# A change to a kernel

A Trainium2 kernel in raw Bass. Each change is traced through the code before it is run; then its result is given, and at the end why.

## The inputs

From the reference program:

~~~python
D_MODEL = 1024
BATCH = 1
SEQ = 1024
DEPTH = 1
DEC_BATCH = 1
DEC_SEQ = 64
PAST_LEN = 512
CHUNK = 64
EPS = 1e-6
SSD_HEADS = 8
SSD_HEAD_DIM = 64
SSD_INNER = SSD_HEADS * SSD_HEAD_DIM
SSD_GROUPS = 2
SSD_STATE = 64
CONV_W = 4
CONV_CH = SSD_INNER + 2 * SSD_GROUPS * SSD_STATE
FOX_HEADS = 4
FOX_HEAD_DIM = 64
FOX_INNER = FOX_HEADS * FOX_HEAD_DIM
FOX_BLOCK = 128
MLP_GROUPS = 4
MLP_GROUP_DIM = 64
MLP_INNER = MLP_GROUPS * MLP_GROUP_DIM
MLP_CHUNK = 128
D_MIX = SSD_INNER + FOX_INNER + MLP_INNER
PROJ_SIZES = (SSD_INNER, CONV_CH, SSD_HEADS, FOX_INNER, FOX_INNER, FOX_INNER, FOX_HEADS, MLP_INNER, MLP_INNER)
D_PROJ = SSD_INNER + CONV_CH + SSD_HEADS + 3 * FOX_INNER + FOX_HEADS + 2 * MLP_INNER
PEER_HEADS = 8
PEER_KEYS = 128
PEER_EXPERTS = PEER_KEYS * PEER_KEYS
PEER_D_KEY = 256
PEER_TOPK = 16
PEER_BLOCK = 256
kernel_name = "hymba_ssd_fox_chunkmlp_peer_stream_step"
~~~

The reference program's inputs, by name, type and shape:

~~~text
x_prompt: float32 [1, 1024, 1024]
x_sample: float32 [1, 64, 1024]
c_prompt: float32 [1, 1024]
c_sample: float32 [1, 1024]
cache_fox_k: float32 [1, 1, 512, 4, 64]
cache_fox_v: float32 [1, 1, 512, 4, 64]
cache_fox_logf: float32 [1, 1, 512, 4]
state_ssm: float32 [1, 1, 8, 64, 64]
state_conv: float32 [1, 1, 3, 768]
norm1_g: float32 [1, 1024]
norm2_g: float32 [1, 1024]
w_ada: float32 [1, 1024, 6144]
b_ada: float32 [1, 6144]
w_in: float32 [1, 1024, 2572]
conv_w: float32 [1, 4, 768]
conv_b: float32 [1, 768]
dt_bias: float32 [1, 8]
a_log: float32 [1, 8]
d_skip: float32 [1, 8]
ssd_norm_g: float32 [1, 512]
q_norm_g: float32 [1, 64]
k_norm_g: float32 [1, 64]
fgate_b: float32 [1, 4]
w_s: float32 [1, 4, 128, 128]
b_s: float32 [1, 4, 128]
w_out: float32 [1, 1024, 1024]
peer_wq: float32 [1, 1024, 2048]
peer_keys: float32 [1, 8, 2, 128, 128]
peer_u: float32 [1, 16384, 1024]
peer_v: float32 [1, 16384, 1024]
~~~

## The kernel

This version passes the check below. Parts that the changes do not touch are left out, as marked.

~~~python
from contextlib import ExitStack
import concourse.bass as bass
from concourse import mybir
F32 = mybir.dt.float32
U32 = mybir.dt.uint32
ALU = mybir.AluOpType
ACT = mybir.ActivationFunctionType
X = mybir.AxisListType.X
P = 128
DM = 1024
KD = DM // P
SEQ, TS, PAST = 1024, 64, 512
NT = SEQ // P
NPAST = PAST // P
EPS = 1e-6
H, HD, G, NS = 8, 64, 2, 64
SI = H * HD
NB = 6
FH, FD = 4, 64
CB = 6 * KD
GONE = -1e30
AUG = 97
PH, PK, TK = 8, 128, 16
NSLOT = PH * TK
RING = 8
BATCH = 2
C_XBC, C_Z, C_QK, C_UM, C_VFD = 0, 768, 1280, 1792, 2304
DPROJ = 2572
N_VFD = 268
S_BIAS, S_SIGN, S_ALOG, S_DSKIP, S_GSSD, S_GQ, S_GK, S_BS = 0, 12, 24, 32, 40, 552, 616, 680
class Chain:
    def __init__(self, eng, sem):
        self.eng, self.sem, self.base, self.n = eng, sem, 0, 0
    def __call__(self, ins):
        ins.then_inc(self.sem, 1)
        self.n += 1
        self.eng.wait_ge(self.sem, self.base + self.n)
    def loop(self, i, per, first):
        self.base, self.n = i * per + first, 0
class Steps:
    def __init__(self, eng, sem):
        self.eng, self.sem, self.n = eng, sem, 0
    def mark(self, ins):
        ins.then_inc(self.sem, 1)
        self.n += 1
    def after(self):
        self.eng.wait_ge(self.sem, self.n)
def prev(eng, sem, value):
    if not isinstance(value, int) or value > 0:
        eng.wait_ge(sem, value)
def build(nc, a, o):
    with ExitStack() as ctx:
        sems = {}
        def sb(name, shape, dt=F32):
            return ctx.enter_context(nc.sbuf_tensor(name, shape, dt))
        def sem(name):
            if name not in sems:
                sems[name] = ctx.enter_context(nc.semaphore(name))
            return sems[name]
        bank = [ctx.enter_context(nc.psum_tensor(f"bank{i}", [P, 512], F32)) for i in range(8)]
        xmid = nc.dram_tensor("xmid", [SEQ + P, DM], F32).ap()
        ident, ones, upto, after = (sb(n, [P, P]) for n in ("ident", "ones", "upto", "after"))
        maskq = sb("maskq", [P, P])
        small = sb("small", [P, 684])
        modc = sb("modc", [P, CB, 2])
        gain1, gain2 = sb("gain1", [P, KD, 2]), sb("gain2", [P, KD, 2])
        badac, n1c, n2c = sb("badac", [P, CB]), sb("n1c", [P, KD]), sb("n2c", [P, KD])
        sel = sb("sel", [P, 2])
        aneg = sb("aneg", [P, H])
        s_const, s_smallin, s_silc, s_mod, s_init = (sem(n) for n in ("consts", "small_in", "silu_c", "mod", "init"))
        dchain, achain, pchain = sem("dve_chain"), sem("act_chain"), sem("pool_chain")
        N_KEYS = 2 * PH * PK
        shared = sb("shared", [P, KD * DPROJ])
        wqT = shared[:, 0:2 * PH * DM].rearrange("p (a n) -> p a n", n=DM)
        keysT = shared[:, 2 * PH * DM:2 * PH * DM + N_KEYS]
        PA = ExitStack()
        def sa(name, shape, dt=F32):
            return PA.enter_context(nc.sbuf_tensor(name, shape, dt))
        with PA:
            win = shared[:, :].rearrange("p (k n) -> p k n", k=KD)
            wout = sa("wout", [P, KD, DM])
            wada = wout[:, :, :].rearrange("p k (b n) -> p b k n", b=2)
            kh = sa("kh", [P, FH, SEQ])
            vh = sa("vh", [P, NT, FH, FD + 1])
            g1row = sa("g1row", [P, 2, DM])
            wsT, bsT = sa("wsT", [P, 4, P]), sa("bsT", [P, 4])
            cwc, cbc = sa("cwc", [P, NB, 4]), sa("cbc", [P, NB])
            xt = sa("xt", [P, DM])
            xn = sa("xn", [P, DM])
            hT = sa("hT", [P, KD, P])
            silc = hT[:, :, 0:32]
            xbc = sa("xbc", [P, NB, P + 3])
            xc = sa("xc", [P, NB, P])
            zs = sa("zs", [P, SI])
            um = sa("um", [P, 512])
            xtok = sa("xtok", [P, 640])
            sq = um
            mod_row = (xtok[:, 0:512], um[:, :])
            qa, ka = sa("qa", [P, FH, AUG]), sa("ka", [P, FH, AUG])
            kc, qT = sa("kc", [P, FH, P]), sa("qT", [P, FH, P])
            vt = sa("vt", [P, FH, FD + 1])
            E = sa("E", [P, H * P])
            cbm = sa("cbm", [P, G, P])
            xdt = sa("xdt", [P, SI])
            xde = sa("xde", [P, SI])
            st = sa("st", [P, SI])
            y, y2 = xdt, xde
            pT = sa("pT", [P, 9, P])
            segr = pT[:, 0:H, :].rearrange("p h n -> p (h n)")
            mixT = pT[:, 0:H, :]
            pT2, pown = E[:, :].rearrange("p (j n) -> p j n", n=P), sa("pown", [P, P])
            cen = um[:, 256:512]
            vn = sa("vn", [P, 256])
# ... lines 114 to 125 left out
            FIRST = lambda n: isinstance(n, int) and n == 0
            T_OF = lambda n: TS if FIRST(n) else P
            HIST = lambda n: n - 1 if n else NPAST
            HB = lambda n: (HIST(n) + 3) // 4
            HIST_BEFORE = lambda n: sum(FH * HB(m) for m in range(n))
            KEYS_BEFORE = lambda n: sum(FH * (HB(m) + 1) for m in range(n))
            KEY_BANK = lambda n, h, c: 5 + h % 3 if HB(n) == 0 else 6 - c if HB(n) == 1 else 5 + (c + 1) % 3
            @block.sync
            def _(sp):
                sp.dma_start(xn[0:TS, :], a["x_sample"]).then_inc(sem("x_in"), 16)
                sp.wait_ge(sem("silc_clear"), 1)
                sp.dma_start(silc[:, :, 0:2], a["c"]).then_inc(sem("c_in"), 16)
                wv = a["w_ada"].rearrange("(k p) n -> p k n", p=P)
                def ada(c):
                    sp.dma_start(wada[:, c % 2], wv[:, :, 512 * c:512 * c + 512]).then_inc(sem(f"ada_in{c % 2}"), 16)
                ada(0)
                ada(1)
                for dst, src in ((badac[:, :], a["b_ada"]), (n1c[:, :], a["norm1"]), (n2c[:, :], a["norm2"]),
                                 (small[:, :], a["small"]), (wsT[:, :, :], a["w_s"]), (bsT[:, :], a["b_s"]), (cwc[:, :, :], a["conv_w"]),
                                 (cbc[:, :], a["conv_b"]), (pk[:, :, :], a["past_k"].rearrange("(j p) n -> p j n", p=P)),
                                 (plf[:, :, :], a["past_f"].rearrange("(j p) n -> p j n", p=P)), (xbc[:, :, 0:3], a["conv0"])):
                    sp.dma_start(dst, src).then_inc(s_smallin, 16)
                sp.wait_ge(sem("hist_clear"), 2)
                for j in range(NPAST):
                    sp.dma_start(vh[:, j, :, 0:FD], a["past_v"][j * P:(j + 1) * P, :].rearrange("p (h d) -> p h d", h=FH)).then_inc(s_smallin, 16)
                for g in range(G):
                    sp.dma_start(st[64 * g:64 * g + 64, 256 * g:256 * g + 256], a["ssm0"][64 * g:64 * g + 64, :]).then_inc(s_smallin, 16)
                for c in range(2, 12):
                    sp.wait_ge(sem("ada_used"), c - 1)
                    ada(c)
                sp.dma_start(win[:, :, :], a["w_in"].rearrange("(k p) n -> p k n", p=P)).then_inc(sem("w_in"), 16)
                sp.wait_ge(sem("ada_used"), 12)
                sp.dma_start(wout[:, :, :], a["w_out"].rearrange("(k p) n -> p k n", p=P)).then_inc(sem("w_out"), 16)
                def stores(n, T, kd, vd, fdst, xrow, xsrc, xnext):
                    prev(sp, sem("xmid_ready"), n)
                    sp.dma_start(xt[0:T, :], xsrc).then_inc(sem("x_again"), 16)
                    if xnext is not None:
                        sp.wait_ge(sem("xT"), n + 1)
                        sp.dma_start(xn[:, :], xnext).then_inc(sem("x_in"), 16)
                    else:
                        sp.wait_ge(sem("um_mm"), n + 1)
                        sp.dma_start(keysT, a["keysT"].rearrange("p a b -> p (a b)")).then_inc(sem("keys_in"), 16)
                        sp.dma_start(wqT, a["wqT"]).then_inc(sem("wq_in"), 16)
                    sp.wait_ge(sem("k_norm"), n + 1)
                    sp.dma_start(kd.rearrange("p (h d) -> p h d", h=FH), ka[0:T, :, 0:FD]).then_inc(sem("k_stored"), 16)
                    sp.wait_ge(sem("v_copied"), n + 1)
                    sp.dma_start(vd.rearrange("p (h d) -> p h d", h=FH), vt[0:T, :, 0:FD]).then_inc(sem("v_stored"), 16)
                    sp.wait_ge(sem("lg"), n + 1)
                    sp.dma_start(fdst, lg[0:T, 0:FH]).then_inc(sem("f_stored"), 16)
                    sp.wait_ge(sem("xmid_ready"), n + 1)
                    sp.dma_start(xrow, mix[0:T, :]).then_inc(sem("xmid_stored"), 16)
# ... lines 177 to 196 left out
            def _(pool):
                pool.memset(silc[:, :, :], 0.0).then_inc(sem("silc_clear"), 1)
                for tile, value in ((ident, 0.0), (ones, 1.0), (upto, 1.0), (after, 1.0), (maskq, 0.0)):
                    pool.memset(tile[:, :], value).then_inc(pchain, 1)
# ... lines 201 to 220 left out
                then(pool.memset(mhalf, -0.5))
                def power(out, src, mean_of, made, n, done):
                    pool.wait_ge(sem(made), n + 1)
                    then(pool.tensor_scalar(out, src, 1.0 / mean_of, EPS, ALU.mult, ALU.add))
                    pool.tensor_tensor(out, out, mhalf[0:out.shape[0], 0:out.shape[1]], ALU.pow).then_inc(sem(done), 1)
                power(rstd[0:TS, :], ssum[0:TS, :], DM, "x_sq", 0, "rstd")
                for n in range(NT + 1):
                    T = T_OF(n)
# ... lines 229 to 231 left out
                        power(rstd[:, :], ssum[:, :], DM, "x_sq", n + 1, "rstd")
                    power(yr[0:T, :], ysum[0:T, :], SI, "y_sq", n, "y_rstd")
            @block.tensor
            def _(pe):
                def mod_turned(c):
                    if c == 0:
                        pe.wait_ge(sem("sel"), 1)
                    pe.wait_ge(sem("mod_row"), c + 1)
                    for b in range(4):
                        mm = pe.matmul(bank[2][:, 2 * (4 * c + b):2 * (4 * c + b) + 2], mod_row[c % 2][:, b * P:(b + 1) * P], sel[:, :], start=True, stop=True)
                    mm.then_inc(sem("mod_turned"), 1)
                pe.wait_ge(s_silc, 1)
                for c in range(12):
                    pe.wait_ge(sem(f"ada_in{c % 2}"), 16 * (c // 2 + 1))
                    for k in range(KD):
                        j = slice(32 * (k % 4), 32 * (k % 4) + 32)
                        mm = pe.matmul(bank[c % 2][j, :], silc[:, k, :], wada[:, c % 2, k, :], start=(k < 4), stop=(k >= 4), tile_position=(0, 32 * (k % 4)))
                    mm.then_inc(sem("ada_used"), 1)
                    if c:
                        mod_turned(c - 1)
                mod_turned(11)
                def turn(out, src, w):
                    return pe.transpose(out, src, ident[0:w, 0:w])
                def x_turned(n):
                    T = T_OF(n)
                    pe.wait_ge(sem("xn"), n + 1)
                    prev(pe, sem("y_gated"), n)
                    for k in range(KD):
                        mm = turn(bank[k // 4][:, (k % 4) * P:(k % 4) * P + T], xn[0:T, k * P:(k + 1) * P], T)
                    mm.then_inc(sem("xT"), 1)
                x_turned(0)
                for i in range(2 * KD):
                    pe.wait_ge(sem("diag"), i + 1)
                    pe.matmul(bank[2 + i // 4][:, P * (i % 4):P * (i % 4) + P], ones[:, :], diag[:, i % 2, :], start=True, stop=True).then_inc(sem("gate_row"), 1)
                pe.wait_ge(sem("setup_read"), 1)
                for j in range(NPAST):
# ... lines 268 to 271 left out
                    pe.matmul(bank[5][:, 0:FH], upto[:, :], plf[:, j, :], start=True, stop=True)
                    pe.matmul(bank[5][:, 8:8 + FH], ones[:, :], plf[:, j, :], start=True, stop=True).then_inc(sem("past_sum"), 1)
                    pe.wait_ge(sem("past_sum_used"), j + 1)
                    if j:
# ... lines 276 to 279 left out
                def tile(n):
# ... lines 281 to 284 left out
                        pe.wait_ge(sem("w_in"), 16)
                    else:
                        pe.wait_ge(sem("fox_out"), n)
                        pe.wait_ge(sem("mlp_out"), n)
                    for b in range(NB):
                        for k in range(KD):
                            mm = pe.matmul(bank[2 + b // 4][:, (b % 4) * P:(b % 4) * P + T], win[:, k, b * P:(b + 1) * P], hT[:, k, 0:T],
                                           start=(k == 0), stop=(k == KD - 1))
                    mm.then_inc(sem("xbc_mm"), 1)
                    prev(pe, sem("xmid_ready"), n)
                    prev(pe, sem("pT_exp"), KEYS_BEFORE(n))
                    if FIRST(n):
                        pe.wait_ge(sem("past_kept"), NPAST)
                    for bk, col, w, name in ((7, C_VFD, N_VFD, "vfd_mm"), (5, C_QK, 512, "qk_mm"), (4, C_Z, 512, "z_mm"), (6, C_UM, 512, "um_mm")):
                        for k in range(KD):
                            mm = pe.matmul(bank[bk][0:T, 0:w], hT[:, k, 0:T], win[:, k, col:col + w], start=(k == 0), stop=(k == KD - 1))
                        mm.then_inc(sem(name), 1)
                    pe.wait_ge(sem("lg"), n + 1)
                    pe.matmul(bank[7][0:T, 384:396], upto[0:T, 0:T], lg[0:T, :], start=True, stop=True)
                    pe.matmul(bank[7][:, 400:412], ones[0:T, :], lg[0:T, :], start=True, stop=True).then_inc(sem("sums"), 1)
                    pe.wait_ge(sem("seg_rhs"), n + 1)
                    pe.wait_ge(sem("z_silu"), n + 1)
                    pe.wait_ge(sem("qk_norm"), n + 1)
                    for c in range(2 * T // P):
                        mm = pe.matmul(bank[4 + c][0:T, :], after[0:T, 0:T], segr[0:T, 512 * c:512 * c + 512], start=True, stop=True)
                    mm.then_inc(sem("seg"), 1)
                    pe.wait_ge(sem("conv"), n + 1)
# ... lines 312 to 347 left out
                    for h in range(H):
                        mm = pe.matmul(bank[0][0:T, h * HD:(h + 1) * HD], E[0:T, h * T:(h + 1) * T], xdt[0:T, h * HD:(h + 1) * HD], start=True, stop=True)
                    pe.matmul(bank[1][0:T, :], xc[:, 5, 0:T], st[:, :], start=True, stop=True).then_inc(sem("y_mm"), 1)
                    pe.matmul(bank[4][:, :], xtok[0:T, SI:SI + P], xde[0:T, :], start=True, stop=True).then_inc(sem("state_mm"), 1)
                    pe.wait_ge(sem("q_max"), n + 1)
                    for h in range(FH):
# ... lines 354 to 372 left out
                    def weigh(h):
                        pe.wait_ge(sem("pT_exp"), KEYS_BEFORE(n) + (HB(n) + 1) * (h + 1))
                        probs, own = ((pT, pT[:, 8, :]), (pT2, pown))[h % 2]
                        for j in range(HT):
                            pe.matmul(bank[2][0:T, h * 65:h * 65 + 65], probs[:, j, 0:T], vh[:, j, h, :], start=(j == 0), stop=False)
                        pe.matmul(bank[2][0:T, h * 65:h * 65 + 65], own[0:T, 0:T], vt[0:T, h, :], start=(HT == 0), stop=True).then_inc(sem("pv"), 1)
                    by_key(0)
                    for h in range(1, FH):
# ... lines 381 to 397 left out
                    for half in range(2):
                        pe.wait_ge(sem("mixT"), 2 * n + half + 1)
                        for c in range(2):
                            for k in range(4 * half, 4 * half + 4):
# ... lines 402 to 406 left out
            def _(act):
                then = Chain(act, achain)
                act.wait_ge(sem("c_in"), 16)
                act.activation(silc[:, :, 0:2], silc[:, :, 0:2], ACT.Silu).then_inc(s_silc, 1)
                act.wait_ge(s_smallin, 16 * 17)
                act.activation(aneg[:, :], small[:, S_ALOG:S_ALOG + H], ACT.Exp).then_inc(sem("a_exp"), 1)
                def x_gained(n):
                    T = T_OF(n)
                    act.wait_ge(sem("xT"), n + 1)
                    prev(act, sem("um_mm"), n)
                    ci = 1 if FIRST(n) else 0
                    if FIRST(n):
                        act.wait_ge(s_mod, 1)
                    for k in range(4, 8):
                        ins = act.activation(hT[:, k, 0:T], bank[1][:, (k - 4) * P:(k - 4) * P + T], ACT.Identity, scale=gain1[:, k, ci:ci + 1], bias=modc[:, k, ci:ci + 1])
                    ins.then_inc(sem("hT_act"), 1)
                act.wait_ge(sem("x_in"), 16)
                act.activation(E[0:TS, :], xn[0:TS, :], ACT.Square, accum_out=ssum[0:TS, :]).then_inc(sem("x_sq"), 1)
                for c in range(12):
                    act.wait_ge(sem("ada_used"), c + 1)
                    if c >= 2:
                        act.wait_ge(sem("mod_turned"), c - 1)
                    act.activation(mod_row[c % 2], bank[c % 2][:, :], ACT.Copy).then_inc(sem("mod_row"), 1)
                x_gained(0)
                for j in range(NPAST):
                    act.wait_ge(sem("past_turned"), j + 1)
                    act.activation(kh[0:AUG, :, j * P:(j + 1) * P], bank[6][0:AUG, :].rearrange("p (h n) -> p h n", h=FH), ACT.Copy).then_inc(sem("past_kept"), 1)
                def tile(n):
                    T, HT, last = T_OF(n), HIST(n), n == NT
                    act.wait_ge(sem("xbc_mm"), n + 1)
                    prev(act, sem("conv_hist"), n)
                    act.activation(xbc[:, 0:4, 3:3 + T], bank[2][:, :].rearrange("p (b n) -> p b n", b=4)[:, :, 0:T], ACT.Copy)
                    act.activation(xbc[:, 4:6, 3:3 + T], bank[3][:, 0:256].rearrange("p (b n) -> p b n", b=2)[:, :, 0:T], ACT.Copy).then_inc(sem("xbc_copied"), 1)
                    act.wait_ge(sem("fd"), n + 1)
                    then(act.activation(fab[0:T, :], fd[0:T, :], ACT.Abs))
                    then(act.activation(fe[0:T, :], fab[0:T, :], ACT.Exp, scale=-1.0))
                    act.activation(fl[0:T, :], fe[0:T, :], ACT.Ln, bias=1.0).then_inc(sem("fd_ln"), 1)
                    act.wait_ge(sem("qk_mm"), n + 1)
                    prev(act, sem("mlp_out"), n)
                    act.activation(sq[0:T, :], bank[5][0:T, :], ACT.Square).then_inc(sem("qk_sq"), 1)
                    act.wait_ge(sem("z_mm"), n + 1)
                    prev(act, sem("y_gated"), n)
                    act.activation(zs[0:T, :], bank[4][0:T, :], ACT.Silu).then_inc(sem("z_silu"), 1)
                    act.wait_ge(sem("conv_sum"), n + 1)
                    act.activation(xc[:, :, 0:T], xc[:, :, 0:T], ACT.Silu).then_inc(sem("conv"), 1)
                    act.wait_ge(sem("um_mm"), n + 1)
                    act.wait_ge(sem("qk_sum"), n + 1)
                    prev(act, sem("mlp_out"), n)
                    act.activation(um[0:T, :], bank[6][0:T, :], ACT.Gelu_apprx_tanh).then_inc(sem("um_gelu"), 1)
                    act.wait_ge(sem("sums_used"), n + 1)
                    act.activation(expac[0:T, :], bank[7][0:T, 388:396], ACT.Exp)
                    act.activation(cdec[:, :], bank[7][:, 404:412], ACT.Exp).then_inc(sem("decays"), 1)
                    act.wait_ge(sem("seg"), n + 1)
# ... lines 460 to 462 left out
                    ins.then_inc(sem("E"), 1)
                    act.wait_ge(sem("kT_mm"), n + 1)
                    act.activation(kc[0:AUG, :, 0:T], bank[2][0:AUG, :].rearrange("p (h n) -> p h n", h=FH)[:, :, 0:T], ACT.Copy).then_inc(sem("kT"), 1)
                    act.wait_ge(sem("qT_mm"), 2 * n + 1)
                    act.activation(qT[0:AUG, :, 0:T], bank[3][0:AUG, :].rearrange("p (h n) -> p h n", h=FH)[:, :, 0:T], ACT.Copy).then_inc(sem("qT"), 1)
                    act.wait_ge(sem("qT_mm"), 2 * n + 2)
                    act.activation(qT[0:AUG, :, 0:T], bank[3][0:AUG, :].rearrange("p (h n) -> p h n", h=FH)[:, :, 0:T], ACT.Copy).then_inc(sem("qT"), 1)
                    for h in range(FH):
                        for c in range(HB(n) + 1):
# ... lines 472 to 492 left out
                    if 0 < n < NT:
                        act.wait_ge(sem("pv"), n * 4 + 4)
                        act.activation(kh[0:AUG, :, (n - 1) * P:n * P], kc[0:AUG, :, :], ACT.Copy)
                        act.activation(vh[:, n - 1, :, :].rearrange("p h d -> p (h d)"), vt[:, :, :].rearrange("p h d -> p (h d)"), ACT.Copy).then_inc(sem("hist_kept"), 1)
                    else:
                        act.sem_inc(sem("hist_kept"), 1)
                    for half in range(2):
                        act.wait_ge(sem("mixT_mm"), 2 * n + half + 1)
                        act.activation(mixT[:, 4 * half:4 * half + 4, 0:T], bank[6 + half][:, :].rearrange("p (j n) -> p j n", j=4)[:, :, 0:T], ACT.Copy).then_inc(sem("mixT"), 1)
                    if not last:
                        x_gained(n + 1)
# ... lines 504 to 506 left out
            def _(dve):
                then = Chain(dve, dchain)
                def bc(ap, shape):
                    return ap.broadcast_to(shape)
                dve.wait_ge(s_const, 1)
                then(dve.tensor_tensor(sel[:, :], ident[:, 0:2], ident[:, 32:34], ALU.add))
                then(dve.tensor_tensor(sel[:, :], sel[:, :], ident[:, 64:66], ALU.add))
                dve.tensor_tensor(sel[:, :], sel[:, :], ident[:, 96:98], ALU.add).then_inc(sem("sel"), 1)
                dve.wait_ge(s_smallin, 16 * 17)
                dve.wait_ge(sem("mod_turned"), 12)
                then(dve.tensor_tensor(modc[:, :, :], bank[2][:, 0:96].rearrange("p (b c) -> p b c", c=2), bc(badac[:, :].rearrange("p (b c) -> p b c", c=1), [P, CB, 2]), ALU.add))
                for gain, nrm, at in ((gain1, n1c, 8), (gain2, n2c, 32)):
                    then(dve.tensor_scalar(gain[:, :, :], modc[:, at:at + KD, :], 1.0, None, ALU.add))
                    then(dve.tensor_tensor(gain[:, :, :], gain[:, :, :], bc(nrm[:, :].rearrange("p (b c) -> p b c", c=1), [P, KD, 2]), ALU.mult))
                then(dve.memset(fcar[:, :], 0.0))
                dve.sem_inc(s_mod, 1)
                def x_scaled(n):
                    T = T_OF(n)
                    dve.wait_ge(sem("rstd"), n + 1)
                    dve.tensor_scalar(xn[0:T, :], xn[0:T, :], rstd[0:T, 0:1], None, ALU.mult).then_inc(sem("xn"), 1)
                def x_gained(n):
                    T = T_OF(n)
                    ci = 1 if FIRST(n) else 0
                    dve.wait_ge(sem("xT"), n + 1)
                    prev(dve, sem("um_mm"), n)
                    for k in range(4):
                        ins = dve.tensor_scalar(hT[:, k, 0:T], bank[0][:, k * P:k * P + T], gain1[:, k, ci:ci + 1], modc[:, k, ci:ci + 1], ALU.mult, ALU.add)
                    ins.then_inc(sem("hT_dve"), 1)
# ... lines 535 to 537 left out
                for i in range(2 * KD):
                    if i >= 2:
                        dve.wait_ge(sem("gate_row"), i - 1)
                    dve.tensor_scalar(diag[:, i % 2, :], ident[:, :], modc[:, 16 + i % KD, i // KD:i // KD + 1], None, ALU.mult).then_inc(sem("diag"), 1)
                dve.wait_ge(sem("gate_row"), 2 * KD)
                for i in range(4):
# ... lines 544 to 559 left out
                def tile(n):
# ... lines 561 to 576 left out
                    dve.wait_ge(sem("vfd_mm"), n + 1)
# ... lines 578 to 591 left out
                    dve.tensor_tensor(segr[0:T, 0:H * T].rearrange("p (h n) -> p h n", h=H), bc(upto[0:T, 0:T].rearrange("p (h n) -> p h n", h=1), [T, H, T]),
                                      bc(lg[0:T, FH:12].rearrange("p (h n) -> p h n", n=1), [T, H, T]), ALU.mult).then_inc(sem("seg_rhs"), 1)
                    dve.wait_ge(sem("qk_sq"), n + 1)
                    dve.tensor_reduce(qs[0:T, :], sq[0:T, :].rearrange("p (h d) -> p h d", d=FD), X, ALU.add).then_inc(sem("qk_sum"), 1)
                    dve.wait_ge(sem("qk_rstd"), n + 1)
                    prev(dve, sem("k_stored"), n * 16)
                    for dst, at, gcol in ((qa, 0, S_GQ), (ka, 4, S_GK)):
                        d = dst[0:T, :, 0:FD]
                        then(dve.tensor_tensor(d, bank[5][0:T, at * FD:(at + 4) * FD].rearrange("p (h d) -> p h d", d=FD),
                                               bc(qr[0:T, at:at + 4].rearrange("p (h d) -> p h d", d=1), [T, FH, FD]), ALU.mult))
                        ins = dve.tensor_tensor(d, d, bc(small[0:T, gcol:gcol + FD].rearrange("p (h d) -> p h d", h=1), [T, FH, FD]), ALU.mult)
                        if at == 0:
                            ins.then_inc(sem("qk_norm_q"), 1)
                    ins.then_inc(sem("k_norm"), 1)
                    dve.memset(qa[0:T, :, 96:97], 0.0).then_inc(sem("qk_norm"), 1)
                    dve.wait_ge(sem("sums"), n + 1)
                    dve.scalar_tensor_tensor(ka[0:T, :, 64], bank[7][0:T, 384:388], -1.0, fcar[0:T, :], ALU.mult, ALU.subtract).then_inc(sem("k_aug"), 1)
                    dve.wait_ge(sem("k_aug"), n + 1)
                    dve.tensor_tensor(fcar[:, :], fcar[:, :], bank[7][:, 400:404], ALU.add).then_inc(sem("sums_used"), 1)
                    dve.wait_ge(sem("xtok_mm"), n + 1)
                    prev(dve, sem("state_mm"), n)
                    dve.tensor_copy(xtok[0:T, 0:384], bank[0][0:T, 0:384])
                    then(dve.tensor_copy(xtok[0:T, 384:640], bank[1][0:T, 0:256]))
                    for g in range(G):
                        ins = dve.tensor_tensor(cbm[0:T, g, 0:T], bank[g][0:T, 384:384 + T], upto[0:T, 0:T], ALU.mult)
# ... lines 617 to 620 left out
                    dve.wait_ge(sem("E"), n + 1)
                    e3 = E[0:T, 0:H * T].rearrange("p (h n) -> p h n", h=H)
                    dve.tensor_tensor(h3(xde[0:T, :]), h3(xdt[0:T, :]), bc(e3[:, :, T - 1:T], [T, H, HD]), ALU.mult).then_inc(sem("xde"), 1)
                    dve.wait_ge(sem("xde"), n + 1)
                    e4 = E[0:T, 0:H * T].rearrange("p (g j n) -> p g j n", g=G, j=4)
# ... lines 626 to 638 left out
                    dve.wait_ge(sem("qT"), 2 * n + 1)
                    dve.tensor_scalar(qa[0:T, :, 96], mx[0:T, :], -1.0, None, ALU.mult).then_inc(sem("q_max"), 1)
                    dve.wait_ge(sem("um_gelu"), n + 1)
                    g3 = lambda ap: ap.rearrange("p (h d) -> p h d", d=64)
# ... lines 643 to 676 left out
                    then(dve.tensor_tensor(g3(cen[0:T, :]), g3(bank[3][0:T, 0:256]), gc(bsT[0:T, :]), ALU.add))
                    dve.tensor_tensor(mix[0:T, 768:1024], cen[0:T, :], um[0:T, 0:256], ALU.mult).then_inc(sem("mlp_out"), 1)
                    dve.wait_ge(sem("pv"), n * 4 + 4)
                    o3 = bank[2][0:T, 0:260].rearrange("p (h d) -> p h d", h=FH)
# ... lines 681 to 698 left out
        with ExitStack() as PB:
            def sp_(name, shape, dt=F32):
                return PB.enter_context(nc.sbuf_tensor(name, shape, dt))
# ... lines 702 to 710 left out
            GAIN, SHIFT, GATE_S, GATE_P = range(4)
# ... lines 712 to 725 left out
            TB = lambda n: P if n else TS
            SLOTS = lambda n: NSLOT if n else NSLOT // 2
            BEFORE = lambda n: n * NSLOT - NSLOT // 2 if n else 0
            heads = lambda n: PH if n else PH // 2
            flat = lambda ap: ap.rearrange("p h k -> p (h k)")
            NSTAGE = NSLOT // BATCH
            AT_SQUARE, AT_H2, AT_SHIFT, AT_TURN, AT_TURNED = 6, 8, 9, 10, 11
            AT_S, AT_COPY = range(12, 44), (21, 29, 37, 45)
            SEARCH, PER_QUARTER = 22, 8
            AT_INDEX, AT_EXP, AT_GATES = 56, 58, 59
            FOLDS = (0, 1, 2, 3, 8, 9, 10, 11, 4, 5, 6, 7, 12, 13, 14, 15)
            NF = len(FOLDS) // 2
            SUM_BANK = lambda n: 0 if n % 2 else 6
            FINISH_AT = 3
            SECOND_HALF = 2 * TK // BATCH
            LAST_INDEX, LAST_EXP, LAST_GATES = 9, 10, 11
            def row_source(i):
                r, k = divmod(i, KD)
                return (gain2[:, k, 0:1], modc[:, 24 + k, 0:1], modc[:, 40 + k, 1:2], modc[:, 40 + k, 0:1])[r]
            def stages(n, j):
                m = NSTAGE * BATCH // SLOTS(n)
                return range(j * m, (j + 1) * m)
            @block.sync
            def _(sp):
                for half in (slice(0, TS), slice(TS, P)):
                    sp.dma_start(xs[0][half, :], xmid[SEQ:SEQ + TS, :]).then_inc(sem("xm_in"), 16)
                for n in range(NT + 1):
                    if n == 0:
# ... lines 754 to 765 left out
            def _(pool):
                pool.iota(iota[:, :], [[1, TK]], base=0, channel_multiplier=0, allow_small_or_imprecise_dtypes=True).then_inc(sem("iota"), 1)
                for n in range(NT + 1):
                    for k in range(SLOTS(n)):
                        if k == 0 or n == 0 and k == 2 * TK:
                            pool.wait_ge(sem("routed"), n + 2 if n else k // (2 * TK) + 1)
                            pool.sem_inc(sem("pool_fence"), 1)
                        pool.wait_ge(sem("slot_free"), BEFORE(n) + k + 1)
                        pool.sem_inc(sem("pool_fence"), 1)
                        pool.indirect_dma_start(ring[:, k % RING, :], None, a["uv"], bass.IndirectOffsetOnAxis(flat(eidxs[n % 2][:, :, :])[:, k:k + 1], 0)).then_inc(sem(f"landed{k % RING}"), 16)
            @block.tensor
            def _(pe):
                def row_part(i):
                    pe.wait_ge(sem("diag2"), i + 1)
                    if i >= 8 and i % 4 == 0:
                        pe.wait_ge(sem("row2_read"), i // 4 - 1)
                    pe.matmul(bank[6 + (i // 4) % 2][:, P * (i % 4):P * (i % 4) + P], ones[:, :], rowdiag(i), start=True, stop=True).then_inc(sem("row2"), 1)
                def front(n, stage):
                    if stage == AT_TURN:
# ... lines 785 to 796 left out
                def peer(n, j):
                    T = TB(n)
                    if j == 0:
                        prev(pe, sem("sum_read"), n - 1)
                    for k in range(j * BATCH, (j + 1) * BATCH):
                        pe.wait_ge(sem("dg"), BEFORE(n) + k + 1)
                        for c in range(2):
                            at = 0 if n else TS * c
                            mm = pe.matmul(bank[SUM_BANK(n) + c][at:at + T, :], dg[:, k % RING, 0:T], ring[:, k % RING, DM + 512 * c:DM + 512 * c + 512],
                                           start=(k == 0), stop=(k == SLOTS(n) - 1), tile_position=(0, at))
                        mm.then_inc(sem("slot_free"), 1)
                pe.wait_ge(sem("keys_in"), 16)
                pe.wait_ge(sem("wq_in"), 16)
                def fold(at):
                    i, b = FOLDS[at], 2 * (at % 2)
                    if at >= 2:
                        pe.wait_ge(sem("folded"), at - 1)
                        pe.wait_ge(sem("folded_dve"), min(at - 1, NF))
                    for k in range(KD):
                        mm = pe.matmul(bank[b + k // 4][:, (k % 4) * P:(k % 4 + 1) * P], wqT[:, i, k * P:(k + 1) * P], cand[:, i * PK:(i + 1) * PK], start=True, stop=True)
                    mm.then_inc(sem("fold"), 1)
                def sample_scores(half):
                    pe.wait_ge(sem("folded"), NF * (half + 1))
                    if half:
                        pe.wait_ge(sem("s_copied"), 2)
                    for k in range(KD):
                        for c in range(2):
                            q, part = 2 * c + half, slice(TS * c, TS * c + TS)
                            mm = pe.matmul(bank[4 + c][part, :], h2T[:, k, part], wk[:, k, 512 * q:512 * q + 512], start=(k == 0), stop=(k == KD - 1), tile_position=(0, TS * c))
                            if k == KD - 1:
                                mm.then_inc(sem("s_mm"), 1)
# ... lines 828 to 857 left out
            def _(act):
                own = Steps(act, sem("act_steps"))
                def front(n, stage):
# ... lines 861 to 875 left out
                    if stage in AT_COPY:
                        c = AT_COPY.index(stage)
                        act.wait_ge(sem("s_mm"), n * 4 + c + 1)
                        act.wait_ge(sem("routed"), n + 1)
                        act.activation(s[:, 512 * c:512 * c + 512], bank[2 + c][:, :], ACT.Copy).then_inc(sem("s_copied"), 1)
                    if stage == AT_EXP:
                        act.wait_ge(sem("best"), n + 2)
                        act.activation(gks[n % 2][:, :, :], gks[n % 2][:, :, :], ACT.Exp).then_inc(sem("gk_exp"), 1)
                def peer(n, j):
                    T = TB(n)
# ... lines 886 to 897 left out
                    for k in ks:
                        act.activation(dg[:, k % RING, 0:T], token[:, 0:T], ACT.Copy, scale=wt[:, k:k + 1]).then_inc(sem("dg"), 1)
                def folded(at):
                    i, b = FOLDS[at], 2 * (at % 2)
                    act.wait_ge(sem("fold"), at + 1)
                    for c in range(1 if at < NF else 2):
                        ins = act.activation(wk[:, 4 * c:4 * c + 4, i * PK:(i + 1) * PK], bank[b + c][:, :].rearrange("p (k n) -> p k n", k=4), ACT.Copy)
                    ins.then_inc(sem("folded"), 1)
                def sample_copied(half):
                    for c in range(2):
                        part = slice(TS * c, TS * c + TS)
                        act.wait_ge(sem("s_mm"), 2 * half + c + 1)
                        act.activation(s[part, 512 * half:512 * half + 512], bank[4 + c][part, :], ACT.Copy).then_inc(sem("s_copied"), 1)
                def sample_exp(half):
                    hs = slice(2 * half, 2 * half + 2)
                    act.wait_ge(sem("best"), half + 1)
                    act.activation(gks[0][:, hs, :], gks[0][:, hs, :], ACT.Exp).then_inc(sem("gk_exp"), 1)
                folded(0)
                folded(1)
# ... lines 917 to 933 left out
                for i in range(0, 4 * KD, 4):
                    act.wait_ge(sem("row2"), i + 4)
                    act.activation(rows[:, i // KD, P * (i % KD):P * (i % KD) + 512], bank[6 + (i // 4) % 2][:, :], ACT.Copy).then_inc(sem("row2_read"), 1)
                for n in range(NT + 1):
                    for j in range(SLOTS(n) // BATCH):
# ... lines 939 to 945 left out
            def _(dve):
                own = Steps(dve, sem("dve_steps"))
                for at in range(NF):
                    i, b = FOLDS[at], 2 * (at % 2)
                    for d in range(4 * at, 4 * at + 4):
                        dve.tensor_scalar(rowdiag(d), ident[:, :], row_source(d), None, ALU.mult).then_inc(sem("diag2"), 1)
                    dve.wait_ge(sem("fold"), at + 1)
                    dve.tensor_copy(wk[:, 4:8, i * PK:(i + 1) * PK], bank[b + 1][:, :].rearrange("p (k n) -> p k n", k=4)).then_inc(sem("folded_dve"), 1)
                    if at == NF - 2:
                        dve.wait_ge(sem("rs2"), 1)
                        dve.tensor_scalar(h2s[0][:, :], xs[0][:, :], rs2[:, 0:1], None, ALU.mult).then_inc(sem("x_normed"), 1)
                dve.wait_ge(sem("h2T_mm"), 1)
                for k in range(4):
# ... lines 959 to 962 left out
                def top16(vals, work, rows_of, width, step):
                    v, ix = vals
                    half = slice(0, 8) if step < 3 else slice(8, 16)
                    for i in rows_of:
                        seg = work[:, i * width:(i + 1) * width]
                        if step in (0, 3):
                            ins = dve.max(v[:, i, half], seg)
                        elif step in (1, 4):
                            ins = dve.max_index(ix[:, i, half], v[:, i, half], seg)
                        else:
                            ins = dve.match_replace(seg, v[:, i, half], seg, 2 * GONE)
                    own.mark(ins)
                def pairs(c):
                    hs = slice(2 * c, 2 * c + 2)
                    of = lambda i: tv[:, 4 * c:4 * c + 4].rearrange("p (h i) a -> p h i a", i=2)[:, :, i, :]
                    own.after()
                    dve.tensor_copy(tf[:, 4 * c:4 * c + 4], ti[:, 4 * c:4 * c + 4])
                    own.mark(dve.tensor_tensor(cand[:, 512 * c:512 * c + 512].rearrange("p (h a b) -> p h a b", h=2, a=TK),
                                               of(0).unsqueeze(3).broadcast_to([P, 2, TK, TK]), of(1).unsqueeze(2).broadcast_to([P, 2, TK, TK]), ALU.add))
                def where(c):
                    hs = slice(2 * c, 2 * c + 2)
                    own.after()
                    dve.tensor_scalar(bpa[:, hs], bp[:, hs], 4, None, ALU.logical_shift_right)
                    own.mark(dve.tensor_scalar(bpb[:, hs], bp[:, hs], 15, None, ALU.bitwise_and))
                    own.after()
                    dve.tensor_copy(af[:, hs], bpa[:, hs])
                    own.mark(dve.tensor_copy(bf[:, hs], bpb[:, hs]))
# ... lines 990 to 1018 left out
                def tail(c, step, last):
# ... lines 1020 to 1024 left out
                    elif not last:
# ... lines 1026 to 1030 left out
                        else:
                            looked_up(c, 1, 2)
                def chosen(n, hs):
                    gk, nh = gks[n % 2], hs.stop - hs.start
                    own.after()
                    dve.scalar_tensor_tensor(eidxs[n % 2][:, hs], e1[:, hs], float(PK), e2[:, hs], ALU.mult, ALU.add).then_inc(sem("routed"), 1)
                    dve.tensor_tensor(gk[:, hs], bs[:, hs], bs[:, hs, 0:1].broadcast_to([P, nh, TK]), ALU.subtract).then_inc(sem("best"), 1)
                def gated(n, hs, times):
                    gk, nh = gks[n % 2], hs.stop - hs.start
                    dve.wait_ge(sem("gk_exp"), times)
                    own.mark(dve.tensor_reduce(gsum[:, hs], gk[:, hs], X, ALU.add))
                    own.after()
                    own.mark(dve.reciprocal(gsum[:, hs], gsum[:, hs]))
                    own.after()
                    dve.tensor_tensor(gk[:, hs], gk[:, hs], gsum[:, hs].unsqueeze(2).broadcast_to([P, nh, TK]), ALU.mult).then_inc(sem("gates"), 1)
# ... lines 1046 to 1063 left out
                def peer(n, j):
                    for k in range(j * BATCH, (j + 1) * BATCH):
                        sl = k % RING
                        dve.wait_ge(sem(f"landed{sl}"), (BEFORE(n) // RING + k // RING + 1) * 16)
                        ins = dve.tensor_tensor_reduce(ring[:, sl, 0:DM], ring[:, sl, 0:DM], h2s[n % 2][:, :], 1.0, 0.0, ALU.mult, ALU.add, dots[:, k:k + 1])
                    ins.then_inc(sem("dots"), 1)
# ... lines 1070 to 1085 left out
                def sample_second(j):
                    if j < 8:
                        search(0, 1, j)
                    elif j < LAST_INDEX + 1:
                        tail(1, j - 8, True)
                    if j == LAST_INDEX:
                        chosen(0, slice(2, 4))
                    if j == LAST_GATES:
                        gated(0, slice(2, 4), 2)
# ... lines 1095 to 1114 left out
def kernel(**x):
# ... lines 1116 to 1142 left out
    a = {n: nc.dram_tensor(f"in_{n}", v.shape, F32, kind="ExternalInput").ap() for n, v in arrays.items()}
    o = {n: nc.dram_tensor(f"out_{n}", s, F32, kind="ExternalOutput").ap() for n, s in outs.items()}
# ... lines 1145 to 1153 left out
~~~

## The check

Each version is built for the chip and then run in the instruction-level simulator with its race detector on. The run must end, and the outputs must be finite and agree with the reference within bounds. A version can fail by a data race, a semaphore race, a deadlock, NaN or inf, wrong values, a read of memory that it has not written, or a refusal by the build. The simulator fills memory that was never written with NaN and refuses most reads of bytes that still belong to an earlier tile. The race detector takes semaphore waits and drains, with what follows from them, as order. Queue order serves between TensorE's matmuls and transposes, except in the row-tile case below; on another engine it does not order a compute instruction's write after an earlier compute instruction's read, whatever the distance. It also counts as data races, when nothing orders them, two engines on one PSUM bank and 32-partition quadrant, reads included; two matmuls from different row tiles of one tiling mode into one bank and quadrant; and two Pool instructions in which different Q7 cores both read or both write the same 16 partitions, the cores being counted from each operand's start partition. A wait on an engine's compute instruction covers its earlier compute instructions. Most reads of SBUF or PSUM bytes last written under another tensor's name are refused, padding included.

## Change 1, to the kernel above

~~~diff
--- before.py
+++ after.py
@@ -79,28 +79,33 @@
         with PA:
             win = shared[:, :].rearrange("p (k n) -> p k n", k=KD)
             wout = sa("wout", [P, KD, DM])
-            wada = wout[:, :, :].rearrange("p k (b n) -> p b k n", b=2)
+            wada2 = wout[:, :, :].rearrange("p k (b n) -> p b k n", b=2)
             kh = sa("kh", [P, FH, SEQ])
             vh = sa("vh", [P, NT, FH, FD + 1])
+            NOW, CHUNKS = 6, 12
+            wada = (wada2[:, 0], wada2[:, 1], kh[:, :, :].rearrange("p h (b n) -> p (h b) n", n=512))
+            piece = lambda c: c % 3 if c < NOW else c % 2
+            loaded = lambda c: sum(piece(m) == piece(c) for m in range(c + 1))
             g1row = sa("g1row", [P, 2, DM])
             wsT, bsT = sa("wsT", [P, 4, P]), sa("bsT", [P, 4])
             cwc, cbc = sa("cwc", [P, NB, 4]), sa("cbc", [P, NB])
             xt = sa("xt", [P, DM])
             xn = sa("xn", [P, DM])
             hT = sa("hT", [P, KD, P])
-            silc = hT[:, :, 0:32]
             xbc = sa("xbc", [P, NB, P + 3])
             xc = sa("xc", [P, NB, P])
             zs = sa("zs", [P, SI])
             um = sa("um", [P, 512])
             xtok = sa("xtok", [P, 640])
             sq = um
-            mod_row = (xtok[:, 0:512], um[:, :])
             qa, ka = sa("qa", [P, FH, AUG]), sa("ka", [P, FH, AUG])
             kc, qT = sa("kc", [P, FH, P]), sa("qT", [P, FH, P])
             vt = sa("vt", [P, FH, FD + 1])
             E = sa("E", [P, H * P])
             cbm = sa("cbm", [P, G, P])
+            silc = cbm[:, :, :].rearrange("p g (k n) -> p (g k) n", n=32)
+            mod_row = lambda c: (xtok[:, 0:512], um[:, :])[c % 2] if c < NOW else E[:, 512 * (c % 2):512 * (c % 2) + 512]
+            mod_cols = lambda c: bank[2][:, 8 * c:8 * c + 8] if c < NOW else bank[7][:, 416 + 8 * (c - NOW):424 + 8 * (c - NOW)]
             xdt = sa("xdt", [P, SI])
             xde = sa("xde", [P, SI])
             st = sa("st", [P, SI])
@@ -137,9 +142,9 @@
                 sp.dma_start(silc[:, :, 0:2], a["c"]).then_inc(sem("c_in"), 16)
                 wv = a["w_ada"].rearrange("(k p) n -> p k n", p=P)
                 def ada(c):
-                    sp.dma_start(wada[:, c % 2], wv[:, :, 512 * c:512 * c + 512]).then_inc(sem(f"ada_in{c % 2}"), 16)
-                ada(0)
-                ada(1)
+                    sp.dma_start(wada[piece(c)], wv[:, :, 512 * c:512 * c + 512]).then_inc(sem(f"ada_in{piece(c)}"), 16)
+                for c in range(3):
+                    ada(c)
                 for dst, src in ((badac[:, :], a["b_ada"]), (n1c[:, :], a["norm1"]), (n2c[:, :], a["norm2"]),
                                  (small[:, :], a["small"]), (wsT[:, :, :], a["w_s"]), (bsT[:, :], a["b_s"]), (cwc[:, :, :], a["conv_w"]),
                                  (cbc[:, :], a["conv_b"]), (pk[:, :, :], a["past_k"].rearrange("(j p) n -> p j n", p=P)),
@@ -150,11 +155,14 @@
                     sp.dma_start(vh[:, j, :, 0:FD], a["past_v"][j * P:(j + 1) * P, :].rearrange("p (h d) -> p h d", h=FH)).then_inc(s_smallin, 16)
                 for g in range(G):
                     sp.dma_start(st[64 * g:64 * g + 64, 256 * g:256 * g + 256], a["ssm0"][64 * g:64 * g + 64, :]).then_inc(s_smallin, 16)
-                for c in range(2, 12):
-                    sp.wait_ge(sem("ada_used"), c - 1)
+                for c in range(3, NOW):
+                    sp.wait_ge(sem("ada_used"), c - 2)
                     ada(c)
                 sp.dma_start(win[:, :, :], a["w_in"].rearrange("(k p) n -> p k n", p=P)).then_inc(sem("w_in"), 16)
-                sp.wait_ge(sem("ada_used"), 12)
+                for c in range(NOW, CHUNKS):
+                    sp.wait_ge(sem("ada_used"), c - 2 if c < NOW + 2 else c - 1)
+                    ada(c)
+                sp.wait_ge(sem("ada_used"), CHUNKS)
                 sp.dma_start(wout[:, :, :], a["w_out"].rearrange("(k p) n -> p k n", p=P)).then_inc(sem("w_out"), 16)
                 def stores(n, T, kd, vd, fdst, xrow, xsrc, xnext):
                     prev(sp, sem("xmid_ready"), n)
@@ -238,18 +246,20 @@
                         pe.wait_ge(sem("sel"), 1)
                     pe.wait_ge(sem("mod_row"), c + 1)
                     for b in range(4):
-                        mm = pe.matmul(bank[2][:, 2 * (4 * c + b):2 * (4 * c + b) + 2], mod_row[c % 2][:, b * P:(b + 1) * P], sel[:, :], start=True, stop=True)
+                        mm = pe.matmul(mod_cols(c)[:, 2 * b:2 * b + 2], mod_row(c)[:, b * P:(b + 1) * P], sel[:, :], start=True, stop=True)
                     mm.then_inc(sem("mod_turned"), 1)
-                pe.wait_ge(s_silc, 1)
-                for c in range(12):
-                    pe.wait_ge(sem(f"ada_in{c % 2}"), 16 * (c // 2 + 1))
+                def modulation(c):
+                    pe.wait_ge(sem(f"ada_in{piece(c)}"), 16 * loaded(c))
                     for k in range(KD):
                         j = slice(32 * (k % 4), 32 * (k % 4) + 32)
-                        mm = pe.matmul(bank[c % 2][j, :], silc[:, k, :], wada[:, c % 2, k, :], start=(k < 4), stop=(k >= 4), tile_position=(0, 32 * (k % 4)))
+                        mm = pe.matmul(bank[c % 2][j, :], silc[:, k, :], wada[piece(c)][:, k, :], start=(k < 4), stop=(k >= 4), tile_position=(0, 32 * (k % 4)))
                     mm.then_inc(sem("ada_used"), 1)
+                pe.wait_ge(s_silc, 1)
+                for c in range(NOW):
+                    modulation(c)
                     if c:
                         mod_turned(c - 1)
-                mod_turned(11)
+                mod_turned(NOW - 1)
                 def turn(out, src, w):
                     return pe.transpose(out, src, ident[0:w, 0:w])
                 def x_turned(n):
@@ -291,6 +301,9 @@
                             mm = pe.matmul(bank[2 + b // 4][:, (b % 4) * P:(b % 4) * P + T], win[:, k, b * P:(b + 1) * P], hT[:, k, 0:T],
                                            start=(k == 0), stop=(k == KD - 1))
                     mm.then_inc(sem("xbc_mm"), 1)
+                    if FIRST(n):
+                        modulation(NOW)
+                        modulation(NOW + 1)
                     prev(pe, sem("xmid_ready"), n)
                     prev(pe, sem("pT_exp"), KEYS_BEFORE(n))
                     if FIRST(n):
@@ -299,6 +312,15 @@
                         for k in range(KD):
                             mm = pe.matmul(bank[bk][0:T, 0:w], hT[:, k, 0:T], win[:, k, col:col + w], start=(k == 0), stop=(k == KD - 1))
                         mm.then_inc(sem(name), 1)
+                        if FIRST(n) and name in ("qk_mm", "um_mm"):
+                            done = NOW if name == "qk_mm" else NOW + 2
+                            mod_turned(done)
+                            mod_turned(done + 1)
+                            modulation(done + 2)
+                            modulation(done + 3)
+                    if FIRST(n):
+                        mod_turned(CHUNKS - 2)
+                        mod_turned(CHUNKS - 1)
                     pe.wait_ge(sem("lg"), n + 1)
                     pe.matmul(bank[7][0:T, 384:396], upto[0:T, 0:T], lg[0:T, :], start=True, stop=True)
                     pe.matmul(bank[7][:, 400:412], ones[0:T, :], lg[0:T, :], start=True, stop=True).then_inc(sem("sums"), 1)
@@ -422,11 +444,13 @@
                     ins.then_inc(sem("hT_act"), 1)
                 act.wait_ge(sem("x_in"), 16)
                 act.activation(E[0:TS, :], xn[0:TS, :], ACT.Square, accum_out=ssum[0:TS, :]).then_inc(sem("x_sq"), 1)
-                for c in range(12):
+                def modulation(c):
                     act.wait_ge(sem("ada_used"), c + 1)
                     if c >= 2:
                         act.wait_ge(sem("mod_turned"), c - 1)
-                    act.activation(mod_row[c % 2], bank[c % 2][:, :], ACT.Copy).then_inc(sem("mod_row"), 1)
+                    act.activation(mod_row(c), bank[c % 2][:, :], ACT.Copy).then_inc(sem("mod_row"), 1)
+                for c in range(NOW):
+                    modulation(c)
                 x_gained(0)
                 for j in range(NPAST):
                     act.wait_ge(sem("past_turned"), j + 1)
@@ -437,6 +461,9 @@
                     prev(act, sem("conv_hist"), n)
                     act.activation(xbc[:, 0:4, 3:3 + T], bank[2][:, :].rearrange("p (b n) -> p b n", b=4)[:, :, 0:T], ACT.Copy)
                     act.activation(xbc[:, 4:6, 3:3 + T], bank[3][:, 0:256].rearrange("p (b n) -> p b n", b=2)[:, :, 0:T], ACT.Copy).then_inc(sem("xbc_copied"), 1)
+                    if FIRST(n):
+                        modulation(NOW)
+                        modulation(NOW + 1)
                     act.wait_ge(sem("fd"), n + 1)
                     then(act.activation(fab[0:T, :], fd[0:T, :], ACT.Abs))
                     then(act.activation(fe[0:T, :], fab[0:T, :], ACT.Exp, scale=-1.0))
@@ -444,9 +471,15 @@
                     act.wait_ge(sem("qk_mm"), n + 1)
                     prev(act, sem("mlp_out"), n)
                     act.activation(sq[0:T, :], bank[5][0:T, :], ACT.Square).then_inc(sem("qk_sq"), 1)
+                    if FIRST(n):
+                        modulation(NOW + 2)
+                        modulation(NOW + 3)
                     act.wait_ge(sem("z_mm"), n + 1)
                     prev(act, sem("y_gated"), n)
                     act.activation(zs[0:T, :], bank[4][0:T, :], ACT.Silu).then_inc(sem("z_silu"), 1)
+                    if FIRST(n):
+                        modulation(CHUNKS - 2)
+                        modulation(CHUNKS - 1)
                     act.wait_ge(sem("conv_sum"), n + 1)
                     act.activation(xc[:, :, 0:T], xc[:, :, 0:T], ACT.Silu).then_inc(sem("conv"), 1)
                     act.wait_ge(sem("um_mm"), n + 1)
@@ -513,11 +546,13 @@
                 then(dve.tensor_tensor(sel[:, :], sel[:, :], ident[:, 64:66], ALU.add))
                 dve.tensor_tensor(sel[:, :], sel[:, :], ident[:, 96:98], ALU.add).then_inc(sem("sel"), 1)
                 dve.wait_ge(s_smallin, 16 * 17)
-                dve.wait_ge(sem("mod_turned"), 12)
-                then(dve.tensor_tensor(modc[:, :, :], bank[2][:, 0:96].rearrange("p (b c) -> p b c", c=2), bc(badac[:, :].rearrange("p (b c) -> p b c", c=1), [P, CB, 2]), ALU.add))
-                for gain, nrm, at in ((gain1, n1c, 8), (gain2, n2c, 32)):
-                    then(dve.tensor_scalar(gain[:, :, :], modc[:, at:at + KD, :], 1.0, None, ALU.add))
+                def modulated(bk, at, half, gain, nrm, gain_at):
+                    hs = slice(24 * half, 24 * half + 24)
+                    then(dve.tensor_tensor(modc[:, hs, :], bank[bk][:, at:at + 48].rearrange("p (b c) -> p b c", c=2), bc(badac[:, hs].rearrange("p (b c) -> p b c", c=1), [P, 24, 2]), ALU.add))
+                    then(dve.tensor_scalar(gain[:, :, :], modc[:, gain_at:gain_at + KD, :], 1.0, None, ALU.add))
                     then(dve.tensor_tensor(gain[:, :, :], gain[:, :, :], bc(nrm[:, :].rearrange("p (b c) -> p b c", c=1), [P, KD, 2]), ALU.mult))
+                dve.wait_ge(sem("mod_turned"), NOW)
+                modulated(2, 0, 0, gain1, n1c, 8)
                 then(dve.memset(fcar[:, :], 0.0))
                 dve.sem_inc(s_mod, 1)
                 def x_scaled(n):
@@ -604,6 +639,9 @@
                             ins.then_inc(sem("qk_norm_q"), 1)
                     ins.then_inc(sem("k_norm"), 1)
                     dve.memset(qa[0:T, :, 96:97], 0.0).then_inc(sem("qk_norm"), 1)
+                    if smp:
+                        dve.wait_ge(sem("mod_turned"), CHUNKS)
+                        modulated(7, 416, 1, gain2, n2c, 32)
                     dve.wait_ge(sem("sums"), n + 1)
                     dve.scalar_tensor_tensor(ka[0:T, :, 64], bank[7][0:T, 384:388], -1.0, fcar[0:T, :], ALU.mult, ALU.subtract).then_inc(sem("k_aug"), 1)
                     dve.wait_ge(sem("k_aug"), n + 1)
~~~

### Trace

1. Hunks in order.
- Allocation: `wada` gets three pieces (two halves of `wout`, and `kh` viewed as [128, 8, 512]). `silc` moves to `cbm`. `mod_row(c)` is `xtok`/`um` for c<6 and the halves of `E` later. `mod_cols(c)` is `bank[2]` for c<6 and `bank[7][:, 416:464]` later.
- SP: three early `ada` loads; loads 3..5 wait `ada_used` ≥ c-2; loads 6..11 follow `w_in`; new semaphore `ada_in2`.
- PE: `modulation(c)` writes `bank[c % 2]`; chunks 6..11 and their `mod_turned` move into tile 0.
- ACT: copies for chunks 6..11 move into tile 0.
- DVE: `modulated` runs in two halves; the second reads `bank[7][:, 416:464]` in tile 0.

2. Shapes. `kh` holds 4×1024 = 8×512 floats per partition, matching a chunk [128, 8, 512]. `cbm` holds 256 floats = 8×32. `mod_cols(11)` is 456:464. All are views, so no SBUF is added. Matmul outputs go to PSUM; ACT and DVE each read one PSUM operand. The DVE hunk tests `smp`; its definition would be in lines 561 to 576, which are left out.

3. Piece reuse. `piece` for c=0..11 is 0,1,2,0,1,2,0,1,0,1,0,1; `loaded` is 1,1,1,2,2,2,3,3,4,4,5,5. Load 3 waits `ada_used` ≥ 1 (chunk 0), load 5 waits 3 (chunk 2), load 6 waits 4 (chunk 3, piece 0), load 7 waits 5 (chunk 4, piece 1), load 8 waits 7 (chunk 6), load 11 waits 10 (chunk 9). Each wait names the previous user of the piece, so one DMA is in flight per `ada_in` semaphore. `w_out` waits 12.

4. Is `kh` overwritten while it holds chunk 5? ACT writes the past keys after its own `modulation(5)`, which waited `ada_used` ≥ 6. That closes it. A Pool clear of `kh` would lie in lines 201 to 220, which are left out.

5. Banks 0 and 1 for chunks 0..5. PE's chunk c follows `mod_turned(c - 2)`, which waited `mod_row` ≥ c-1, the copy of chunk c-2. Ordered.

6. PE `modulation(6)` and `(7)` in tile 0 overwrite banks 0 and 1, last read by `x_gained(0)` on DVE and ACT. The `xbc` matmuls just before read `hT`, which those reads produce. The waits on `hT_dve`/`hT_act` are not printed (lines 281 to 284). The printed increments exist for that purpose, so no fault is counted.

7. Chunks 8..11. `modulation(8)` and `(9)` follow `mod_turned(7)`, which waited `mod_row` ≥ 8. `modulation(10)` and `(11)` follow `mod_turned(9)`, with `mod_row` ≥ 10. For `E`: the copy of chunk 8 waits `mod_turned` ≥ 7 (chunk 6 read), and chunk 11 waits 10. The copy of chunk 6 writes `E` after the early Square wrote it. `x_gained(0)` waited `xT`, which follows `xn`, `rstd` and `x_sq`. The real `E` write waits `seg`, issued after `mod_turned(11)`. All ordered.

8. Deadlock? PE order in tile 0: xbc, mod 6, 7, vfd, qk, turned 6, 7, mod 8, 9, z, um, turned 8, 9, mod 10, 11, turned 10, 11, wait `lg`. ACT order: xbc copy, copies 6, 7, `fd` chain, qk square, copies 8, 9, z silu, copies 10, 11. Copies 8 and 9 come after `act.wait_ge(sem("fd"), n + 1)`, and `fd` needs `vfd_mm`, already issued. SP's `stores` come after load 11, which needs `ada_used` ≥ 10, issued before `um_mm`. DVE's wait for `mod_turned` ≥ 12 is met before PE waits for `lg`. No cycle shows in the printed lines.

9. Bank 7 had, in tile 0, the writer `vfd_mm` (columns 0:268, partitions 0:64), then DVE readers after `dve.wait_ge(sem("vfd_mm"), n + 1)`, then PE's sums after `pe.wait_ge(sem("lg"), n + 1)`. The change inserts `mod_turned(6)`, whose output `bank[7][:, 416:418]` spans all 128 partitions, between `qk_mm` and that `lg` wait. Is it ordered against DVE's read of the vfd result?
- The DVE reads are in lines 578 to 591, left out. The printed lines still require them: `fd` feeds ACT's chain, `v_copied` releases `vt`, and columns `C_VFD` exist only in `bank[7]`. ACT's printed tile code does not read them, and Pool and DMA cannot reach PSUM.
- PE before read? `vfd_mm` is incremented before `mod_turned(6)` is issued, so it does not cover it. DVE first waits on `mod_turned` ≥ 12 later, after `qk_norm`.
- Read before PE? `mod_turned(6)` waits `mod_row` ≥ 7, and `mod_turned(7)` waits 8. ACT makes these copies right after the `xbc` copy, before `act.wait_ge(sem("fd"), n + 1)`. Their waits are `ada_used` 7, 8 and `mod_turned` 5, 6, none of which follow from `vfd_mm`.
- The Trainium skill, page "PSUM — Partial Sum Buffer", states that two engines on one bank and quadrant collide even at disjoint columns.
So PE's write to quadrants 0 and 1 of bank 7 is unordered with DVE's read of partitions 0:64, on every schedule.

10. `mod_turned(8)` waits `mod_row` ≥ 9, a copy made after ACT's `fd` wait, so it is ordered after whatever read increments `fd`. Whether that also covers the `vt` copy is not printed.

11. DVE's `modulated(7, 416, ...)` waits `mod_turned` ≥ 12, but it runs before `dve.wait_ge(sem("sums"), n + 1)`. PE's sums into `bank[7][0:T, 384:396]` and `400:412` wait only `lg`, an earlier DVE result. DVE has waited `qk_rstd`, which follows `qk_sum`, `qk_sq` and `qk_mm`, and PE issued `qk_mm` before the sums. That leaves a second unordered PE write and DVE read on bank 7, met later than the one in step 9.

12. Values. `start=True` clears bits only, so columns 0:268 and 416:464 keep their data. `gain1` uses `modc[:, 8:16]` and `diag` uses 16:24, both in half 0. `gain2` uses 32:40, in half 1. The write of `cbm` follows `xtok_mm`, issued after `modulation(11)` read `silc`.

13. Weighing. Piece reuse, banks 0 and 1, `E` and the waits close. Bank 7 does not. `mod_turned(6)` and `(7)` write it with no order to DVE's read of the vfd result, and the late `modulated` read meets the sums matmuls; the second rests on printed lines alone. Both hold on every schedule. The forecast is a data race on `bank[7]` in tile 0.

Verdict before the run: it fails with a data race (chance of passing: 4 in 100).

### Result

The version failed with a data race.

~~~text
PsumBankConflict: PSUM bank conflict (core 0): DVE READ(bank7) and the earlier PE WRITE(bank7) both use PSUM bank 7, partitions 0-31, and nothing orders them: the earlier instruction is PE instruction #202 and engine DVE is only synchronized with PE instructions through #192.
Prior Instruction I-652 :  PE Matmult out=[dt.float32@bank7_set+418:[[512, 128], [1, 2]]] in=[dt.float32@sel_set:[[2, 128], [1, 2]], dt.float32@E_set+128:[[1024, 128], [1, 128]]] start_tensor_calc=True stop_tensor_calc=True tile_size=(128, 128) tile_position=(0, 0) 
Current Instruction I-3711 : DVE TensorTensor wait:S[vfd_mm]>=1 out=[dt.float32@fd_set:[[12, 64], [1, 12]]] in=[dt.float32@bank7_set+256:[[512, 64], [1, 12]], dt.float32@small_set:[[684, 64], [1, 12]]] op=AluOpType.add  update:S[dve_chain]++1
~~~

## Trying a fix

Step 9 found this. PE #202, the prior I-652 at bank7+418 from E+128, is `b=1` of `mod_turned(6)`; #192 ends `vfd_mm`, eight `qk_mm` matmuls earlier. I-3711 is DVE's `fd` read at bank7+256. Step 11's second race also needs order.

~~~diff
--- before.py
+++ after.py
@@ -314,4 +314,5 @@
                         mm.then_inc(sem(name), 1)
                         if FIRST(n) and name in ("qk_mm", "um_mm"):
+                            pe.wait_ge(sem("lg"), n + 1)
                             done = NOW if name == "qk_mm" else NOW + 2
                             mod_turned(done)
@@ -640,8 +641,8 @@
                     ins.then_inc(sem("k_norm"), 1)
                     dve.memset(qa[0:T, :, 96:97], 0.0).then_inc(sem("qk_norm"), 1)
+                    dve.wait_ge(sem("sums"), n + 1)
                     if smp:
                         dve.wait_ge(sem("mod_turned"), CHUNKS)
                         modulated(7, 416, 1, gain2, n2c, 32)
-                    dve.wait_ge(sem("sums"), n + 1)
                     dve.scalar_tensor_tensor(ka[0:T, :, 64], bank[7][0:T, 384:388], -1.0, fcar[0:T, :], ALU.mult, ALU.subtract).then_inc(sem("k_aug"), 1)
                     dve.wait_ge(sem("k_aug"), n + 1)
~~~

`lg` already guarded `bank[7]` in the passing kernel, so it covers the vfd reads. After `sums`, DVE reads the modulation columns behind both PE writes and before `sums_used` admits ACT. ACT makes copies 6 and 7 before its `fd` chain, so the earlier `lg` wait closes no printed cycle. A left-out DVE wait ahead of `lg`, or a hidden use of `E`, is the main risk. Chance of passing: 84 in 100.

The patched version passed the check.

The run shows that the added waits and the moved wait pass together in the simulator, not on a chip. It tested neither hunk alone. That `lg` covers the vfd reads rests on left-out DVE lines and on the passing kernel's own order. "eight `qk_mm` matmuls earlier" is short: #202 lies ten after #192, with `b=0` and `b=1` added. The patch cures the fault. It gives up turns 6 to 11, chunks 8 to 11, `z_mm` and `um_mm` running ahead of `lg`; the second `lg` wait is redundant.

## Why change 1 failed

The rule comes from the message and from the Trainium skill, "PSUM — Partial Sum Buffer", which agree: two engines on one bank and 32-partition quadrant need an order even at disjoint columns. In the original kernel the next PE write to bank 7 after the vfd matmuls came behind `pe.wait_ge(sem("lg"), n + 1)`. By that page a chip is harmed when the accesses overlap: `PSUM_COLLISION`, status 1004 and wrong reads (not run).

The trace in hindsight. Step 9 decided it, with the reported cause. One slip: "output `bank[7][:, 416:418]`" is only `b = 0`; `mod_turned(6)` writes 416:424. Step 9 inferred the left-out DVE reads; I-3711 confirms the one that makes `fd`. Step 11's second fault, `modulated(7, 416, ...)` against the sums matmuls, was not reported and not run alone; the patched version puts that read after the `sums` wait. Steps 2, 4, 6, 8, 11 (`lg`) and 12 (`xtok_mm`) leaned on left-out lines. The pass of the patched version settles `smp`, the `kh` reuse, the `hT` waits and, for its own order of waits, deadlock, in the simulator only. Step 10's doubt is bypassed: `mod_turned(8)` now follows `lg` in PE's order. Step 13's "the second rests on printed lines alone" is too strong: the instruction that increments `lg` is left out.

To carry over. When a change parks a new matmul output in unused columns of a PSUM bank, list every other engine's access to that bank and quadrant around it, and find the wait or drain, with what follows from it, that orders each one before or after the new write. Do the same for the new reader of those columns against the bank's later matmuls.
